# A change to a kernel

A Trainium2 kernel in raw Bass. Each change is traced through the code before it is run; then its result is given, and at the end why.

## The inputs

From the reference program:

~~~python
D_MODEL = 1024
BATCH = 1
SEQ = 512
DEPTH = 2
DEC_BATCH = 8
DEC_SEQ = 8
PAST_LEN = 4096
PAGE_SIZE = 128
N_META = 16
RET_HEADS = 4
RET_DK = 256
RET_DV = 512
RET_QK = RET_HEADS * RET_DK
RET_V = RET_HEADS * RET_DV
CHUNK = 128
ROPE_BASE = 10000.0
LRU_WIDTH = 1536
LRU_BLOCKS = 16
LRU_BLOCK = LRU_WIDTH // LRU_BLOCKS
CONV_W = 4
LRU_C = 8.0
EPS = 1e-6
SPLIT_IDX = (RET_QK,
             2 * RET_QK,
             2 * RET_QK + RET_V,
             2 * RET_QK + 2 * RET_V,
             2 * RET_QK + 2 * RET_V + LRU_WIDTH,
             2 * RET_QK + 2 * RET_V + 2 * LRU_WIDTH,
             2 * RET_QK + 2 * RET_V + 2 * LRU_WIDTH + D_MODEL)
IN_COLS = 2 * RET_QK + 2 * RET_V + 2 * LRU_WIDTH + 2 * D_MODEL
kernel_name = "hybrid_retention_rglru_meta_step"
_drawn_inputs = setup_inputs
def setup_inputs(seed: int = 0) -> dict:
    key = jax.random.key(seed)
    ks = jax.random.split(key, 24)
    f32 = jnp.float32
    a0 = jax.random.uniform(ks[12], (DEPTH, LRU_WIDTH), f32, 0.9, 0.999)
    return {
        "x_prompt": jax.random.normal(ks[0], (BATCH, SEQ, D_MODEL), f32),
        "x_sample": jax.random.normal(ks[1], (DEC_BATCH, DEC_SEQ, D_MODEL), f32),
        "state_ret": 0.3 * jax.random.normal(ks[2], (DEPTH, DEC_BATCH, RET_HEADS, RET_DK, RET_DV), f32),
        "state_conv": jax.random.normal(ks[3], (DEPTH, DEC_BATCH, CONV_W - 1, LRU_WIDTH), f32),
        "state_rglru": 0.5 * jax.random.normal(ks[4], (DEPTH, DEC_BATCH, LRU_WIDTH), f32),
        "meta_tokens": jax.random.normal(ks[5], (N_META, D_MODEL), f32),
        "ln_gain": 1.0 + 0.02 * jax.random.normal(ks[6], (DEPTH, D_MODEL), f32),
        "w_in": jax.random.normal(ks[7], (DEPTH, D_MODEL, IN_COLS), f32) * D_MODEL ** -0.5,
        "conv_w": jax.random.normal(ks[8], (DEPTH, CONV_W, LRU_WIDTH), f32) * CONV_W ** -0.5,
        "conv_b": 0.01 * jax.random.normal(ks[9], (DEPTH, LRU_WIDTH), f32),
        "w_r": jax.random.normal(ks[10], (DEPTH, LRU_BLOCKS, LRU_BLOCK, LRU_BLOCK), f32) * LRU_BLOCK ** -0.5,
        "b_r": 0.01 * jax.random.normal(ks[11], (DEPTH, LRU_WIDTH), f32),
        "w_i": jax.random.normal(ks[13], (DEPTH, LRU_BLOCKS, LRU_BLOCK, LRU_BLOCK), f32) * LRU_BLOCK ** -0.5,
        "b_i": 0.01 * jax.random.normal(ks[14], (DEPTH, LRU_WIDTH), f32),
        "lru_lambda": jnp.log(a0) - jnp.log1p(-a0),
        "gn_gain": 1.0 + 0.02 * jax.random.normal(ks[15], (DEPTH, RET_V), f32),
        "w_a": jax.random.normal(ks[16], (DEPTH, RET_V, D_MODEL), f32) * RET_V ** -0.5,
        "w_b": jax.random.normal(ks[17], (DEPTH, LRU_WIDTH, D_MODEL), f32) * LRU_WIDTH ** -0.5,
        "w_o": jax.random.normal(ks[18], (DEPTH, D_MODEL, D_MODEL), f32) * D_MODEL ** -0.5,
        "final_gain": 1.0 + 0.02 * jax.random.normal(ks[19], (D_MODEL,), f32),
    }
def setup_inputs(seed=0):
    import zlib
    import numpy as np
    out = dict(_drawn_inputs(seed))
    spreads = {}
    factors = {'b_r': 23.056, 'b_i': 8.0, 'gn_gain': 6.314, 'final_gain': 8.029}
    for name, (base, spread) in spreads.items():
        noise = np.random.default_rng([zlib.crc32(name.encode()), seed]).standard_normal(out[name].shape)
        drawn = base * np.exp(spread * noise) if base else spread * noise
        out[name] = __import__('jax').numpy.asarray(drawn.astype(out[name].dtype))
    for name, factor in factors.items():
        out[name] = (out[name] * factor).astype(out[name].dtype)
    return out
~~~

## The kernel

This version passes the check below. Parts that the changes do not touch are left out, as marked.

~~~python
import concourse.bass as bass
from concourse import mybir
from contextlib import ExitStack
import numpy as np
D_MODEL, DEPTH, SEQ, N_META = 1024, 2, 512, 16
DEC_BATCH, DEC_SEQ, PAST_LEN = 8, 8, 4096
HEADS, DK, DV = 4, 256, 512
LRU, LRU_BLOCK, CONV_W, LRU_C = 1536, 96, 4, 8.0
EPS, ROPE_BASE = 1e-6, 10000.0
P = 128
TP = N_META + SEQ
TS = DEC_BATCH * DEC_SEQ
# ... lines 13 to 22 left out
RING = 4
# ... lines 24 to 92 left out
        decay[h] = np.where(x >= 0, np.exp(log_g[h] * np.maximum(x, 0)), 0) * scale
        d = r[None, :] - r[:, None]
        ok = (d >= 0) & (seq[None, :] == seq[:, None])
        c[:TAIL, C_D4 + h * TAIL:C_D4 + (h + 1) * TAIL] = np.where(ok, np.exp(log_g[h] * np.maximum(d, 0)), 0) * scale
        for j in range(4):
            c[:, C_KD + h * TB + j] = np.exp(log_g[h] * (TP - 1 - P * j - p)) * scale
        c[:TAILP, C_KD + h * TB + 4] = np.exp(log_g[h] * (TAILP - 1 - r[:TAILP])) * scale
        c[TAILP:TAIL, C_KD + h * TB + 4] = np.exp(log_g[h] * (DEC_SEQ - 1 - (r[TAILP:] - TAILP) % DEC_SEQ)) * scale
        c[:, C_GQ + h * DEC_SEQ:C_GQ + (h + 1) * DEC_SEQ] = np.exp(log_g[h] * (np.arange(DEC_SEQ) + 1))
        decay[h][:, LATE:] = np.exp(log_g[h] * (np.arange(LATE, TP) - (TP - 1)))
        c[:, C_G8 + h] = np.exp(log_g[h] * DEC_SEQ)
    c[:, C_ID:C_ID + P] = np.eye(P)
    decay[HEADS] = decay[0]
    return c, decay
class Phase:
    def __init__(self, before, passes, units, jobs):
        ring = [name for name, _ in jobs if name[0] != "apart"]
        self.passes, self.units, self.count = passes, units, len(ring)
        self.job0, self.unit0, self.full0 = before
        self.index, self.ends, self.nth = {name: n for n, name in enumerate(ring)}, {}, {}
        full = done = 0
        for name, ends in jobs:
            self.ends[name] = ends
            if ends:
                done += ends
            else:
                full += 1
            self.nth[name] = done if ends else full
        self.full = full
        assert done == units and len(ring) % RING == 0 and units % RING == 0
        self.after = (self.job0 + passes * len(ring), self.unit0 + passes * units, self.full0 + passes * full)
def halves(name, ends):
    return [((name, 0), 0), ((name, 1), ends)]
def phases():
    r = []
    for t in range(4):
        r += halves(("proj", t), 1)
    r += [(("apart", u), 1) for u in range(3)] + [(("v", j), j // 3) for j in range(4)]
    for t in range(8, 11):
        slot = [(("grown", t - 8, i), 0) for i in range(2)]
        if t == 8:
            r += halves(("proj", t), 1) + slot
        elif t == 9:
            r += [((("proj", t), 0), 0)] + slot + [((("proj", t), 1), 1)]
        else:
            r += [((("proj", t), 0), 0)]
        if t == 9:
            r += [(("score", n), 0) for n in range(len(SCORE_JOBS))]
    r += [(("inner", j), 0) for j in range(4)] + [((("proj", 10), 1), 1)]
    r += [(("oT", c), 0) for c in range(4)] + [((("proj", 11), 0), 0), (("oT", 4), 0), ((("proj", 11), 1), 1)]
    for m in range(0, 8, 2):
        r += [((("wa", m + i), n), n * i) for n in range(2) for i in range(2)]
    l = []
    for g in range(2):
        def apart(which):
            return [(("apart", g, which, gate, n), 0) for gate in range(2) for n in range(2)]
        for t in range(5):
            l += halves(("proj", g, t), 1)
        l += apart(0) + halves(("proj", g, 5), 1) + apart(1)
        for gate in range(2):
            l += halves(("gate", g, 3, gate), 0)
        l += apart(2)
    four = [x for t in range(4) for x in halves(("proj", t), 1)]
    b = []
    for m in range(8):
        b += halves(("wb", m), (12 * (m + 1)) // 8 - (12 * m) // 8)
    out = {}
    at = (0, 0, 0)
    for name, passes, units, jobs in (("R", HEADS, 16, r), ("L", 2, 12, l), ("GA", 2, 4, four), ("B", 1, 12, b),
                                      ("O", 2, 4, four)):
        out[name] = Phase(at, passes, units, jobs)
        at = out[name].after
    return out, at
PH, (JOBS_LAYER, UNITS_LAYER, FULL_LAYER) = phases()
UNITS = DEPTH * UNITS_LAYER
B_AT = PH["B"].unit0
TILE_PAIRS = KT // 2
PRODUCTS = 7
PART_UNITS = TILE_PAIRS * PRODUCTS
PART_RING = 2 * RING
# ... lines 173 to 179 stand in the diff
    l, at = divmod(u, UNITS_LAYER)
    return (at + PART_RING // 4 * ((l + (at >= B_AT)) % 2)) % RING
def part_place(n):
    return n // PRODUCTS * PRODUCTS + LOAD_ORDER.index(n % PRODUCTS)
def part_slot(l, n):
    return (part_place(n) + RING * l) % PART_RING
def stored(u):
    l, at = divmod(u, UNITS_LAYER)
    return l * STORED_LAYER + (at if at < B_AT else at + KT)
assert PART_UNITS % PART_RING == RING and UNITS_LAYER % RING == 0 and B_AT % RING == 0
def trunk(nc, x_in, w_units, gate_w, packs, final_gain, consts, decay, state_ret,
          y_out, ret_p, ret_s, conv_out, h_out):
    f32, f32r = mybir.dt.float32, mybir.dt.float32r
    ALU, ACT = mybir.AluOpType, mybir.ActivationFunctionType
    MUL, ADD, SUB = ALU.mult, ALU.add, ALU.subtract
    ds = bass.ds
    ctx = ExitStack()
    with ctx:
        top = [nc.sbuf_base]
        def keep(name, shape, dt=f32):
            at = (top[0] + 31) // 32 * 32
            top[0] = at + int(np.prod(shape[1:])) * 4
            return nc.alloc_sbuf_tensor_at(name, shape, dt, offset=at)
        def alias(name, of_offset, shape, dt=f32):
            return nc.alloc_sbuf_tensor_at(name, shape, dt, offset=of_offset)
        xn_hi, xn_lo = keep("xn_hi", [P, KT, T], f32r), keep("xn_lo", [P, KT, T], f32r)
        w_hi = keep("w_hi", [P, RING, 1024], f32r)
        top[0] = (top[0] + 31) // 32 * 32
        w_raw = alias("w_raw", top[0], [P, RING, 1024])
        w_lo = keep("w_lo", [P, RING, 1024], f32r)
        acc = keep("acc", [P, KT, T])
        cst = keep("cst", [P, C_W])
        dec = keep("dec", [P, TP])
        lp = keep("lp", [P, L_W])
        fgain = keep("fgain", [P, KT])
        gn_half = keep("gn_half", [P, HEADS * 4])
        lam_c, lam_nc = keep("lam_c", [P, LT]), keep("lam_nc", [P, LT])
        tiny = keep("tiny", [P, 6, LT])
        conv_new = keep("conv_new", [P, LT, SEQS, 3])
        h_new = keep("h_new", [P, LT, SEQS])
        minus_half = keep("minus_half", [P, 8])
        eps = minus_half[:, TB:TB + 1]
        h_first = keep("h_first", [P, DEC_BATCH])
        spare = keep("spare", [P, 8])
        ones = keep("ones", [P, P])
        region = (top[0] + 31) // 32 * 32
        def place(plan, start):
            at, out = start, {}
            for name, shape, dt in plan:
                at = (at + 31) // 32 * 32
                out[name] = (at, nc.alloc_sbuf_tensor_at(name, shape, dt, offset=at))
                at += int(np.prod(shape[1:])) * 4
            assert at <= nc.sbuf_usable_end, (at, nc.sbuf_usable_end)
            return out
        R = place([("qk", [P, 4, T], f32), ("qk_hi", [P, 4, T], f32r), ("vo", [P, TB * 512], f32),
                   ("vtok_lo", [P, TB, DV], f32r), ("vtok_hi", [P, TB, DV], f32r),
                   ("ktok", [P, TB, DK], f32), ("ktok_hi", [P, TB, DK], f32r),
                   ("kst", [P, 2, DK], f32r), ("vst", [P, 2, DV], f32r), ("kst3", [P, DK], f32r),
                   ("sc", [P, SC_W], f32), ("sc_hi", [P, SC_W], f32r),
                   ("qt", [P, 2, 2 * P], f32), ("qt_hi", [P, 2, 2 * P], f32r), ("qx", [P, 2, QUAD], f32),
                   ("stats", [P, TB, 6], f32), ("mv", [P, TB, 2], f32),
                   ("rstd_gn", [P, TB], f32),
                   ("zz", [P, 4, T], f32), ("qz", [P, 2, DEC_BATCH * QUAD], f32), ("S", [P, S_RING, 2, DV], f32)], region)
        qk, vo, vtok_lo, vtok_hi, ktok, ktok_hi, kst, vst, kst3, sc, sc_hi, zz, qz, S = (
            R[n][1] for n in ("qk", "vo", "vtok_lo", "vtok_hi", "ktok", "ktok_hi", "kst", "vst", "kst3",
                              "sc", "sc_hi", "zz", "qz", "S"))
        assert R["qk_hi"][0] == R["qk"][0] + 4 * T * 4
        qk_lohi = alias("qk_lohi", R["qk"][0], [P, 2, 4, T], f32r)
        qk_lo, qk_hi = qk_lohi[:, 0, :, :], qk_lohi[:, 1, :, :]
        ktok_lo = alias("ktok_lo", R["ktok"][0], [P, TB, DK], f32r)
        sc_lo = alias("sc_lo", R["sc"][0], [P, SC_W], f32r)
        oa = alias("oa", R["qk"][0], [P, 4, T])
        oa_lo = alias("oa_lo", R["qk"][0], [P, 4, T], f32r)
        oa_hi = alias("oa_hi", R["qk_hi"][0], [P, 4, T], f32r)
        rot = alias("rot", R["zz"][0], [P, 2, T])
        so_far = []
        for stage, n in enumerate(("qk", "qk_hi")):
            so_far.append((alias(f"sofar_hi{stage}", R[n][0], [P, 2, DV], f32r),
                           alias(f"sofar_lo{stage}", R[n][0] + 2 * DV * 4, [P, 2, DV], f32r)))
        s512 = alias("s512", R["qk"][0], [P, 2, DV])
        tails = alias("tails", R["ktok"][0], [P, DV])
        assert 4 * DV <= 4 * T
        Sp = alias("Sp", R["sc"][0], [P, 2, DV])
        assert 2 * DV <= 2 * SC_W
        qt, qt_hi, qx = R["qt"][1], R["qt_hi"][1], R["qx"][1]
# ... lines 265 to 268 left out
        Lr = place([("ob", [P, LT, T], f32), ("xpad", [P, 3, XPAD], f32), ("ct", [P, 624], f32),
# ... lines 270 to 280 left out
        Mr = place([("ob_hi", [P, LT, T], f32r), ("xT", [P, KT, T], f32)], Lr["xpad"][0])
# ... lines 282 to 292 left out
        Nr = place([("sq", [P, 2, T], f32), ("sqs", [P, KT // 2, T], f32)], region)
        sq, sqs = (Nr[n][1] for n in ("sq", "sqs"))
        assert region + (2 + KT // 2) * T * 4 <= R["vo"][0]
        Xr = place([("xg_hi", [P, KT, T], f32r), ("xg_lo", [P, KT, T], f32r)], R["vo"][0])
# ... lines 297 to 311 left out
        pair = [ctx.enter_context(nc.psum_tensor(f"bank{i}", [P, 2 * 512], f32)) for i in range(RING // 2)]
        pair += [ctx.enter_context(nc.psum_tensor(n, [P, 2 * 512], f32)) for n in ("sums", "last")]
        bank = [pair[i // 2][:, i % 2 * 512:i % 2 * 512 + 512] for i in range(RING)]
# ... lines 315 to 322 left out
        unit_in = [sem(f"unit_in{i}") for i in range(RING)]
        unit_hi, unit_lo, unit_done = sem("unit_hi"), sem("unit_lo"), sem("unit_done")
        psum_full = sem("psum_full")
        bank_free = [sem(f"bank_free{i}") for i in range(RING)]
# ... lines 327 to 367 left out
        part_in = [sem(f"part_in{i}") for i in range(PART_RING)]
        s1_in, s3_in = [sem("s1_in0"), sem("s1_in1")], [sem("s3_in0"), sem("s3_in1")]
        part_sum, part_hi, part_lo, part_done = sem("part_sum"), sem("part_hi"), sem("part_lo"), sem("part_done")
# ... lines 371 to 383 left out
        def psum_of(ph, name):
            return bank[PH[ph].index[name] % RING]
        def freed(ph, name):
            return bank_free[PH[ph].index[name] % RING]
        def wait_bank(eng, ph, l, it, name):
            p = PH[ph]
            n = p.index[name]
            eng.wait_ge(bank_free[n % RING], l * (JOBS_LAYER // RING) + it * (p.count // RING)
                        + ((p.job0 + n) // RING + 1))
# ... lines 393 to 398 left out
            return sum(each[:n]) + sum(1 for j in range(k + 1) if j % GROUP[n])
        def is_value(u):
            at = u % UNITS_LAYER
            return at < HEADS * 16 and 4 <= at % 16 < 8
        def arrived(u):
            return 16 * sum(2 if is_value(n) else 1 for n in range(u + 1) if slot(n) == slot(u))
        def unit_of(ph, l, it, i):
            p = PH[ph]
            return l * UNITS_LAYER + it * p.units + p.unit0 + i
        def part_arrived(l, n):
            return 16 * sum(1 for m in range(l + 1) for k in range(PART_UNITS)
                            if (m < l or part_place(k) <= part_place(n)) and part_slot(m, k) == part_slot(l, n))
        def part_of(tile, l, n):
            at = part_slot(l, n)
            return tile[:, at // 2, at % 2 * 4 * P:at % 2 * 4 * P + 4 * P]
        def v_bank(j):
            return psum_of("R", ("v", j)) if j < 4 else v_last
        def split_hi(act, ph, l, it, i):
            u = unit_of(ph, l, it, i + AHEAD)
            if u >= UNITS:
                return
            act.wait_ge(unit_in[slot(u)], arrived(u))
            act.activation(w_hi[:, slot(u), :], w_raw[:, slot(u), :], ACT.Copy).then_inc(unit_hi, 1)
        def split_lo(dve, ph, l, it, i):
            u = unit_of(ph, l, it, i + AHEAD)
            if u >= UNITS:
                return
            dve.wait_ge(unit_hi, u + 1)
            dve.tensor_tensor(w_lo[:, slot(u), :], w_raw[:, slot(u), :], w_hi[:, slot(u), :].bitcast(f32),
                              SUB).then_inc(unit_lo, 1)
        block = ctx.enter_context(nc.Block())
        @block.sync
        def _(sp):
            def load_x(n):
                a, b = LOADS[n]
                sp.dma_start(acc[:, a:b, :].rearrange("p k t -> p (k t)"), x_in[:, a * T:b * T])\
                    .then_inc(x_init[n], 16)
            def load_unit(i):
                sp.dma_start(w_raw[:, i, :], w_units[i]).then_inc(unit_in[i], 16)
            load_x(0)
            sp.dma_start(w_raw[:, 0, 0:4 * P], w_units[0][:, 0:4 * P]).then_inc(first_in, 16)
            load_x(1)
            load_x(2)
            sp.dma_start(w_raw[:, 0, 4 * P:8 * P], w_units[0][:, 4 * P:8 * P]).then_inc(unit_in[0], 16)
            load_x(3)
            load_unit(1)
            load_x(4)
            sp.dma_start(cst[:, 0:C_D4], consts[:, 0:C_D4]).then_inc(trig_in, 16)
            load_unit(2)
            sp.dma_start(cst[:, C_D4:C_W], consts[:, C_D4:C_W]).then_inc(const_in, 16)
            load_unit(3)
            sp.dma_start(fgain[:, :], final_gain).then_inc(const_in, 16)
            sp.wait_ge(zero_ready, 1)
            sp.dma_start(k_scr[:, 3], kst3[0:TAIL, :].bitcast(f32)).then_inc(scr_in, 16)
            for n in range(2):
                sp.dma_start(v_scr[:, 3, :, n * DK:n * DK + DK], kst3[0:TAIL, :].bitcast(f32)).then_inc(vscr_in, 16)
            def key_rows(hh):
                sp.wait_ge(ktok_ready, hh + 1)
                if hh:
                    sp.wait_ge(st_in, hh * 64)
                for n, src in enumerate((ktok_hi, ktok_lo, ktok_hi)):
                    sp.dma_start(k_scr[:, n], src[0:TAIL, 4, :].bitcast(f32)).then_inc(scr_in, 16)
            def key_stack(hh):
                if hh % HEADS == 0:
                    sp.wait_ge(zero_ready, hh // HEADS + 1)
                sp.wait_ge(scr_in, 16 + hh * 48 + 48)
                sp.dma_start(kst[:, :, :].bitcast(f32), stacked(k_scr)).then_inc(st_in, 16)
                sp.dma_start(kst3[0:STACK * TAILP, :].bitcast(f32), k_scr[0:2].rearrange("s p r e -> (s p r) e"))\
                    .then_inc(st_in, 16)
            def value_rows(hh):
                sp.wait_ge(vth_ready, hh * TB + 1)
                for n in range(2):
                    sp.dma_start(v_scr[:, n], vtok_hi[0:TAIL, 4, :].bitcast(f32)).then_inc(vscr_in, 16)
                sp.wait_ge(v_tail_ready, hh + 1)
                sp.dma_start(v_scr[:, 2], vtok_lo[0:TAIL, 4, :].bitcast(f32)).then_inc(vscr_in, 16)
            def value_stack(hh):
                sp.wait_ge(vscr_in, 32 + hh * 48 + 48)
                sp.dma_start(vst[:, :, :].bitcast(f32), stacked(v_scr)).then_inc(st_in, 16)
                sp.dma_start(vst3[0:STACK * TAILP, :].bitcast(f32), v_scr[0:2].rearrange("s p r e -> (s p r) e"))\
                    .then_inc(st_in, 16)
            def stacked(scr):
                return scr[2:10].rearrange("(g q) p r e -> (q p r) g e", g=2)
            def load_parts(l):
                taken_by = [n // PRODUCTS * PRODUCTS + LOAD_ORDER[n % PRODUCTS] for n in range(PART_UNITS)]
                for place, n in enumerate(taken_by):
                    if place < PART_RING:
                        sp.wait_ge(unit_done, l * UNITS_LAYER + B_AT - RING + place // 2 + 1)
                    else:
                        sp.wait_ge(part_done, l * PART_UNITS + taken_by[place - PART_RING] + 1)
                    m, k = PART_FROM[n % PRODUCTS]
                    sp.dma_start(part_of(w_raw, l, n), w_units[l * STORED_LAYER + B_AT + n // PRODUCTS * 2 + m]
                                 [:, k * 4 * P:k * 4 * P + 4 * P]).then_inc(part_in[part_slot(l, n)], 16)
            for u in range(RING, UNITS):
                l, at = u // UNITS_LAYER, u % UNITS_LAYER
                if at == B_AT:
                    load_parts(l)
                if B_AT <= at < B_AT + RING:
                    sp.wait_ge(part_done, l * PART_UNITS + PART_UNITS - 2 * (B_AT + RING - at) + 2)
                else:
                    sp.wait_ge(unit_done, u + 1 - RING)
                if is_value(u):
                    n = at % 16 - 4
                    for i in range(2):
                        k = 2 * n + i
                        sp.dma_start(w_raw[:, slot(u), i * DV:i * DV + DV].rearrange("p (c w) -> p c w", c=4),
                                     w_units[stored(u) - n:stored(u) - n + 4, :, k * P:k * P + P]
                                     .rearrange("c p w -> p c w")).then_inc(unit_in[slot(u)], 16)
                else:
                    sp.dma_start(w_raw[:, slot(u), :], w_units[stored(u)]).then_inc(unit_in[slot(u)], 16)
                if at < HEADS * 16:
                    hh = l * HEADS + at // 16
                    if at % 16 == 9:
                        key_rows(hh)
                    elif at % 16 == 10:
                        value_rows(hh)
                        key_stack(hh)
                        value_stack(hh)
            for n, (a, b) in enumerate(cut(DEPTH - 1)):
                for k in range(0, KT, 2):
                    sp.wait_ge(y_ready, n * (KT // 2) + k // 2 + 1)
                    sp.dma_start(y_out.rearrange("p (k t) -> p k t", k=KT)[:, k:k + 2, a:b], yT[:, k:k + 2, a:b])\
                        .then_inc(y_stored, 16)
            sp.wait_ge(y_stored, 16 * KT)
        @block.gpsimd
        def _(pool):
            pool.memset(eps[:, :], EPS)
            pool.memset(minus_half[:, 0:TB], -0.5)
            pool.drain().then_inc(eps_ready, 1)
            pool.wait_ge(x_init[len(LOADS) - 1], 16)
            pool.dma_start(lp[:, KT:L_W], packs[0][:, KT:L_W]).then_inc(lp_in, 16)
            pool.dma_start(dec[:, :], decay[0]).then_inc(dec_in, 16)
            def power(tiles, rows, n):
                pool.wait_ge(var_ready, n)
                pool.tensor_tensor(rstd_gn[0:rows, tiles], mv[0:rows, tiles, 1], minus_half[0:rows, tiles],
                                   ALU.pow).then_inc(rsd_ready, 1)
            for l in range(0, DEPTH):
                if l >= 1:
                    pool.wait_ge(x_ready, l * KT)
                pool.memset(qx[:, :, :], 0.0).then_inc(qz_clear, 1)
                pool.memset(qz[:, :, :], 0.0).then_inc(qz_clear, 1)
                pool.memset(kst3[:, :].bitcast(f32), 0.0)
                pool.drain().then_inc(zero_ready, 1)
                if l == 0:
                    pool.wait_ge(std_ready, 2)
                for h in range(0, HEADS):
                    hh = l * HEADS + h
                    def uses(slot):
                        return len(range(slot, DEC_BATCH, S_RING))
                    def load_state(n):
                        s, b = n % S_RING, ORDER[n]
                        src = state_ret[ds(l, 1), b, ds(h, 1), :].rearrange("l h (c p) e -> p (l h c) e", c=2)
                        pool.dma_start(S[:, s, :, :], src).then_inc(s_in[s], 16)
                    def store_state(n):
                        s, b = n % S_RING, ORDER[n]
                        dst = ret_s[ds(l, 1), b, ds(h, 1), :].rearrange("l h (c p) e -> p (l h c) e", c=2)
                        pool.dma_start(dst, S[:, s, :, :]).then_inc(s_out[s], 16)
                    for n in range(S_RING):
                        load_state(n)
                    if h == 0:
                        for k in range(KT):
                            pool.wait_ge(xnh_ready, l * KT + k + 1)
                            apart(pool)
                            pool.tensor_tensor(xn_lo[:, k, :], xnf[:, k % 2, :], xn_hi[:, k, :].bitcast(f32), SUB)\
                                .then_inc(xn_ready, 1)
                        pool.drain()
                    pool.wait_ge(ktok_ready, hh + 1)
                    pool.memset(vst3[STACK * TAILP:P, :].bitcast(f32), 0.0)
                    pool.drain().then_inc(rest_ready, 1)
                    for pair in range(S_RING // PAIRED):
                        pool.wait_ge(s_upd, hh * (DEC_BATCH // PAIRED) + (pair + 1))
                        apart(pool)
                        for n in range(pair * PAIRED, pair * PAIRED + PAIRED):
                            store_state(n)
                        for n in range(pair * PAIRED, pair * PAIRED + PAIRED):
                            pool.wait_ge(s_out[n], (hh * uses(n) + 1) * 16)
                            apart(pool)
                            load_state(n + S_RING)
                    power(slice(0, 4), P, hh * 2 + 1)
                    power(slice(4, 5), P, hh * 2 + 2)
                    pool.wait_ge(on_ready, hh * 2 + 2)
                    for k in range(3):
# ... lines 580 to 608 left out
                def mixes(g):
                    gg = l * GROUPS + g
                    pool.wait_ge(gw_free, l * 6 + g + 2)
                    for tiles_done, parts in ((2, ((0, 0, 96, 128), (0, 1, 0, 96), (1, 1, 64, 128))), (3, ((1, 2, 0, 64),))):
                        for which, ready in enumerate((xch_ready, xcl_ready)):
# ... lines 614 to 635 left out
                for two in range(TILE_PAIRS):
                    for part, (m, k), landed in ((S1, (1, 1), s1_in), (S3, (0, 0), s3_in)):
                        n = two * PRODUCTS + part
                        pool.wait_ge(part_in[part_slot(l, n)], part_arrived(l, n))
                        pool.dma_start(part_of(w_raw, l, n), w_units[l * STORED_LAYER + B_AT + 2 * two + m]
# ... lines 641 to 657 left out
        def _(act):
# ... lines 659 to 705 left out
            for l in range(0, DEPTH):
# ... lines 707 to 711 left out
                for h in range(0, HEADS):
# ... lines 713 to 789 left out
                    for k, piece in enumerate(pieces(l)):
# ... lines 791 to 808 left out
                def xb(it, g, t):
# ... lines 810 to 816 left out
                    for n, (a, b) in enumerate(HALVES):
# ... lines 818 to 838 left out
                def tanh_zl(it, g, t):
# ... lines 840 to 846 left out
                    for n, (a, b) in enumerate(cut(l)):
# ... lines 848 to 851 left out
                def gates(it, g, which):
                    for gate, (dst, bias) in enumerate(((rr, L_BR), (ii, L_BI))):
                        if which == 3:
                            name = (("gate", g, 3, gate), 1)
                            both = pair[PH["L"].index[name] % RING // 2]
# ... lines 857 to 928 left out
                def part_high(two, part):
                    n = two * PRODUCTS + part
                    if part == S1:
                        act.wait_ge(s1_in[two % 2], 16 * (l * (TILE_PAIRS // 2) + two // 2 + 1))
                    elif part == S3:
                        act.wait_ge(s3_in[two % 2], 16 * (l * (TILE_PAIRS // 2) + two // 2 + 1))
                    elif part in (S2, S4):
                        act.wait_ge(part_sum, (l * TILE_PAIRS + two) * 2 + (1 if part == S2 else 2))
# ... lines 937 to 944 left out
                def keep_sum(two, product, ps, to, ready):
                    act.wait_ge(part_done, l * PART_UNITS + two * PRODUCTS + product + 1)
# ... lines 947 to 957 left out
                part_high(0, A11)
                part_high(0, S1)
# ... lines 960 to 963 left out
                part_high(0, S2)
                part_high(0, A12)
# ... lines 966 to 969 left out
                for two in range(TILE_PAIRS):
                    x, more = bank[two % 2], two + 1 < TILE_PAIRS
                    keep_sum(two, A11, x, 0, snap1_ready)
                    keep_sum(two, S1, bank[2], 1, snap5_ready)
                    part_high(two, S3)
                    keep_sum(two, S2, x, 2, snapu_ready)
                    part_high(two, S4)
                    part_high(two, A22)
# ... lines 978 to 980 left out
                    if more:
                        part_high(two + 1, A11)
# ... lines 983 to 987 left out
                    if more:
                        part_high(two + 1, S1)
# ... lines 990 to 992 left out
                    if more:
                        part_high(two + 1, S2)
                        part_high(two + 1, A12)
# ... lines 996 to 999 left out
                    act.wait_ge(part_done, l * PART_UNITS + two * PRODUCTS + A22 + 1)
# ... lines 1001 to 1032 left out
            for n, (a, b) in enumerate(cut(DEPTH - 1)):
# ... lines 1034 to 1042 left out
        def _(dve):
# ... lines 1044 to 1049 left out
            for i in range(RING):
# ... lines 1051 to 1068 left out
            for n, (a, b) in enumerate(LOADS):
# ... lines 1070 to 1086 left out
            for l in range(0, DEPTH):
# ... lines 1088 to 1113 left out
                for h in range(0, HEADS):
# ... lines 1115 to 1155 left out
                    for i in range(11):
                        turn = rot_k if h == 0 and i == 3 else rot
                        if i < 4:
                            at = i // 2 * 2
                            for n, (a, b) in enumerate(cut(l) if i < 2 else HALVES):
# ... lines 1161 to 1246 left out
                        if i == 7:
                            for n, j in enumerate(VALUE_ORDER[1:]):
# ... lines 1249 to 1370 left out
                    for two in range(KT // 2):
                        for n, (a, b) in enumerate(cut(l)):
# ... lines 1373 to 1433 left out
                def silu(it, g, t):
                    gg = l * GROUPS + it * 2 + g
                    for n, (a, b) in enumerate(cut(l)):
# ... lines 1437 to 1532 left out
                def part_low(two, part):
                    n = two * PRODUCTS + part
                    dve.wait_ge(part_hi, l * PART_UNITS + n + 1)
                    dve.tensor_tensor(part_of(w_lo, l, n), part_of(w_raw, l, n), part_of(w_hi, l, n).bitcast(f32),
                                      SUB).then_inc(part_lo, 1)
                def part_add(two, part, other):
                    n, m = two * PRODUCTS + part, two * PRODUCTS + other
                    dve.wait_ge(part_in[part_slot(l, n)], part_arrived(l, n))
                    if other == S1:
# ... lines 1542 to 1545 left out
                def both_sums(two, product, ps, kept, ready, to, tile, a, b):
                    dve.wait_ge(part_done, l * PART_UNITS + two * PRODUCTS + product + 1)
# ... lines 1548 to 1569 left out
                part_low(0, A11)
                part_add(0, S2, S1)
                part_low(0, S1)
                right_low(2, mix2_lo[:, :, 0:wide], of_right(mix2), mix2_hi[:, :, 0:wide])
                part_add(0, S4, S2)
                part_low(0, S2)
                part_low(0, A12)
                right_low(3, edge_lo[:, :, 0:wide], of_right(edge), edge_hi[:, :, 0:wide])
                for two in range(TILE_PAIRS):
# ... lines 1579 to 1583 left out
                    part_low(two, S3)
                    part_low(two, S4)
                    both_sums(two, A12, bank[3], 0, snap1_ready, c11_ready, 2 * two, a0, b0)
                    part_low(two, A22)
                    both_sums(two, S3, x, 1, snap5_ready, c22_ready, 2 * two + 1, a1, b1)
                    if more:
                        part_low(two + 1, A11)
                    else:
                        split_lo(dve, "B", l, 0, 0 - AHEAD)
                    both_sums(two, S4, bank[2], 2, snapu_ready, c12_ready, 2 * two, a1, b1)
                    if more:
                        part_add(two + 1, S2, S1)
                        part_low(two + 1, S1)
                        part_add(two + 1, S4, S2)
                        part_low(two + 1, S2)
                        part_low(two + 1, A12)
# ... lines 1600 to 1615 left out
                for m in range(KT):
                    for n, (a, b) in enumerate(cut(l)):
# ... lines 1618 to 1690 left out
        def _(pe):
# ... lines 1692 to 1714 left out
            def project_first(ph, l, it, ready, first=0, left=None, sums_at=None, behind=3, parted=False):
                x_hi, x_lo = left or (xn_hi, xn_lo)
                columns = cut(l)
                for step in range(KT + behind):
                    if step == sums_at:
                        square_sums(l)
                    for i, k in ((first, step), (first + 1, step - behind)):
# ... lines 1722 to 1727 left out
                        for n, (a, b) in enumerate(columns):
# ... lines 1729 to 1759 left out
            for l in range(0, DEPTH):
                for h in range(0, HEADS):
# ... lines 1762 to 1850 left out
                    for n, parts in enumerate(SCORE_JOBS):
# ... lines 1852 to 1881 left out
                    def inner(i):
                        name = ("inner", i)
                        wait_bank(pe, "R", l, h, name)
                        for n, (j, at) in enumerate(INNER[i]):
# ... lines 1886 to 1940 left out
                    for two in range(KT // 2):
                        i = 12 + two
                        wait_unit("R", l, h, i)
                        for n, (a, b) in enumerate(cut(l)):
# ... lines 1945 to 1959 left out
                def gates(it, g, which):
# ... lines 1961 to 1964 left out
                    for gate in range(2):
# ... lines 1966 to 1970 left out
                        for n, (a, b) in enumerate(HALVES):
# ... lines 1972 to 1996 left out
                def product(two, part, ps, x_hi, x_lo, start):
                    n = two * PRODUCTS + part
                    pe.wait_ge(part_lo, l * PART_UNITS + n + 1)
# ... lines 2000 to 2007 left out
                    ins.then_inc(part_done, 1)
# ... lines 2009 to 2013 left out
                for two in range(TILE_PAIRS):
# ... lines 2015 to 2020 left out
                    product(two, A11, x, xn_hi[:, 0:4, a0:b0], xn_lo[:, 0:4, a0:b0], True)
# ... lines 2022 to 2026 left out
                    product(two, S1, y, diff_hi[:, :, 0:wide], diff_lo[:, :, 0:wide], True)
# ... lines 2028 to 2030 left out
                    product(two, S2, x, mix2_hi[:, :, 0:wide], mix2_lo[:, :, 0:wide], False)
# ... lines 2032 to 2035 left out
                    product(two, A12, z, xn_hi[:, 4:KT, a0:b0], xn_lo[:, 4:KT, a0:b0], True)
# ... lines 2037 to 2039 left out
                    product(two, S3, x, edge_hi[:, :, 0:wide], edge_lo[:, :, 0:wide], False)
                    pe.wait_ge(snap5_ready, pairs + 1)
                    product(two, S4, y, xn_hi[:, 4:KT, a1:b1], xn_lo[:, 4:KT, a1:b1], False)
# ... lines 2043 to 2045 left out
                    product(two, A22, x, xn_hi[:, 0:4, a1:b1], xn_lo[:, 0:4, a1:b1], False)
# ... lines 2047 to 2109 left out
def gate_blocks(w_r, w_i):
    out = np.zeros((DEPTH, GROUPS, P, 2, len(PAIRS), P), w_r.dtype)
    for gate, w in enumerate((w_r, w_i)):
        for l in range(DEPTH):
            for g in range(GROUPS):
# ... lines 2115 to 2117 left out
                for q, (o, k) in enumerate(PAIRS):
# ... lines 2119 to 2132 left out
    for at, name in ((L_CB, "conv_b"), (L_BR, "b_r"), (L_BI, "b_i"), (L_LAM, "lru_lambda")):
# ... lines 2134 to 2167 left out
~~~

## The check

Each version is built for the chip and then run in the instruction-level simulator with its race detector on. The run must end, and the outputs must be finite and agree with the reference within bounds. A version can fail by a data race, a semaphore race, a deadlock, NaN or inf, wrong values, a read of memory that it has not written, or a refusal by the build. The simulator fills memory that was never written with NaN and refuses most reads of bytes that still belong to an earlier tile.

## Change 1, to the kernel above

~~~diff
--- before.py
+++ after.py
@@ -173,7 +173,7 @@
 STORED_LAYER = UNITS_LAYER + KT
 A11, S1, S2, A12, S3, S4, A22 = range(PRODUCTS)
 PART_FROM = ((0, 0), (1, 0), (0, 0), (0, 1), (1, 0), (0, 1), (1, 1))
-LOAD_ORDER = (A11, S1, S2, S3, A12, S4, A22)
+LOAD_ORDER = (A11, S1, S2, S3, S4, A12, A22)
 OB_HIGH = ((0, 1, 2), (3, 4, 5), (6, 7, 8), (9,))
 OB_LOW = ((), (0, 1, 2, 3), (4, 5, 6), (7, 8, 9))
 def slot(u):
~~~

### Trace

1. The diff has one hunk. `LOAD_ORDER` goes from (A11, S1, S2, S3, A12, S4, A22) to (A11, S1, S2, S3, S4, A12, A22), in numbers (0,1,2,4,3,5,6) to (0,1,2,4,5,3,6). It feeds `part_place`, `part_slot`, `part_arrived`, `part_of` and `taken_by`. It therefore touches the places of parts in `w_raw`/`w_hi`/`w_lo`, and the semaphores `part_in` and `part_done`. No shape or bank changes.

2. Is the permutation used consistently? The old order was its own inverse; the new one is a 3-cycle, so a mixed-up direction would show. `part_place` uses `LOAD_ORDER.index(n % PRODUCTS)`: A12 (3) gives 5, S3 (4) gives 3, S4 (5) gives 4. `taken_by` uses `LOAD_ORDER[n % PRODUCTS]`: place 3 gives 4, place 4 gives 5, place 5 gives 3. These are inverses, so the DMA for a place lands in the slot its consumers name. This closes.

3. Can the loads deadlock? From place 8 on the queue waits `part_done` for `taken_by[place - PART_RING] + 1`. Place 8 (S1 of pair 1) waits for A11 of pair 0, place 9 for S1, place 10 (S3) for S2, place 11 (S4) for S3 (count 5), place 12 (A12) for S4 (count 6), place 13 (A22) for A12 (count 4), place 14 (A11 of pair 2) for A22. Each awaited product belongs to the earlier pair, whose parts are all at lower places. ACT and DVE ask for A12 of pair 1 only after `part_high(two, S4)` and `part_low(two, S4)`, so the S4 product of pair 0 does not depend on it. No cycle is found.

4. Do the arrival counts hold? `part_arrived` compares `part_place(k) <= part_place(n)` among parts of one slot, and two loads of one slot are eight places apart, separated by the `part_done` wait. `part_add(two + 1, S4, S2)` waits on S4's own `part_in`; S2's slot is reloaded only after the S2 product. This closes too.

5. What follows the parts? After `load_parts(l)` the four units at `B_AT <= at < B_AT + RING` wait for `l * PART_UNITS + PART_UNITS - 2 * (B_AT + RING - at) + 2`. With `PART_UNITS` = 28 the layer-0 counts are 22, 24, 26 and 28. These constants do not consult `LOAD_ORDER`.

6. Which slots do they take? `slot(u)` for l = 0, with `B_AT % RING == 0`, is (at + 2) % 4: units 0 to 3 of B take slots 2, 3, 0, 1. A unit slot covers two part slots (`at // 2`). The last places 20 to 27 use part slots 4, 5, 6, 7, 0, 1, 2, 3.
   - Unit 0, slot 2: places 20 and 21, n = 20 and 21; needs 22, has 22.
   - Unit 1, slot 3: places 22 and 23, n = 22 and 23; needs 24, has 24.
   - Unit 2, slot 0: places 24 and 25. In the old order n = 25 (S3) and 24 (A12); needs 26. In the new order n = 25 (S3) and 26 (S4); needs 27, has 26.
   - Unit 3, slot 1: places 26 and 27, now n = 24 and 27; needs 28, has 28.

7. Does the missing count matter, given that the DMA writes only `w_raw`? `w_raw = alias("w_raw", top[0], ...)` is followed by `w_lo = keep("w_lo", ...)` at the same aligned offset, so they are the same bytes. `part_low` puts S4's low half there, and the product waits for `part_lo` and reads the split weights on the tensor engine. The product's body is left out, but `part_lo` is its printed gate.

8. Does another wait order the DMA behind product 26? The sync queue's earlier waits are 22 and 24, and the largest in `load_parts` is for place 27, i.e. product at place 19 (n = 17 or 19 at most). Count 26 means S3 of pair 3 is complete; S4 is the next product. Nothing orders the 1024-column load of slot 0 with S4's read of columns 512 to 1023. The Trainium skill's architecture page says engines run in parallel and are ordered only through semaphores.

9. Layer 1 rotates both mappings by the same half ring, so the fault recurs.

10. Forecast: slot mapping, arrival counts and load waits survive; the handover to unit 2 of B is one product short. The overwrite of S4's `w_lo` bytes is unordered on every schedule and is met in layer 0, before any output comparison. A data race is expected.

Verdict before the run: it fails with a data race (chance of passing: 4 in 100).

### Result

The version failed with a data race.

~~~text
RaceCondition: Single-core race (core 0)
WRITE(w_raw_52) without proper synchronization with prior op READ(w_lo_53) which is PE instruction #5424, but this WRITE is only synchronized with PE instructions through #5422. The current op is SDMA packets on HWDGE queue of SP (qSPDynamicHW) engines 0,1,2,3,4,5,6,7,8,9,10,11,12,13,14,15 (#194 on engine 0).
Prior Instruction I-15082 :  PE Matmult out=[dt.float32@bank1_set:[[1024, 128], [1, 296]]] in=[dt.float32r@xn_hi_49_set+2664:[[4736, 128], [1, 296]], dt.float32r@w_lo_53_set+512:[[4096, 128], [1, 128]]] start_tensor_calc=False stop_tensor_calc=False tile_size=(128, 128) tile_position=(0, 0) 
Current Instruction I-482 :  SP DMACopy wait:S[part_done]>=26 out=[dt.float32@w_raw_52_set:[[4096, 128], [1, 1024]]] in=[dt.float32@in_w_units_set+13893632:[[1024, 128], [1, 1024]]] queue=qSPDynamicHW mode=Copy oob_is_err=True cce_op=AluOpType.bypass single_packet=False ant_dge_precooked=True  update:S[unit_in0]+=16
~~~

## Trying a fix

Step 6 found it: the DMA is unit 2 of B, waiting `part_done` >= 26 and writing all 1024 columns of slot 0 in `w_raw`. The prior PE read, `w_lo` from byte offset 512, lies in S4 (n = 26), so the wait must reach 27.

~~~diff
--- before.py
+++ after.py
@@ -494,5 +494,7 @@
                     load_parts(l)
                 if B_AT <= at < B_AT + RING:
-                    sp.wait_ge(part_done, l * PART_UNITS + PART_UNITS - 2 * (B_AT + RING - at) + 2)
+                    place = PART_UNITS - 2 * (B_AT + RING - at)
+                    last = max(k // PRODUCTS * PRODUCTS + LOAD_ORDER[k % PRODUCTS] for k in (place, place + 1))
+                    sp.wait_ge(part_done, l * PART_UNITS + last + 1)
                 else:
                     sp.wait_ge(unit_done, u + 1 - RING)
~~~

The four waits of a layer become 22, 24, 27 and 28, each the largest product of its slot's two parts plus one. The load of unit 2 then follows the S4 product, in both layers. The risk is a wait cycle if a left-out split of unit 2 stood before work S4 needs; the printed calls for S4 and `snap5_ready` come earlier, so that is unlikely. The order inside `load_parts` already closes. Chance of passing: 90 in 100.

The patched version passed the check.

The run passes with the load order of change 1 kept and all four hand-over waits of a layer computed from `LOAD_ORDER`; the patched version was not run on a chip. This cures the fault: unit 2 waits one product more, which its slot needs, and the other three counts stay. The cause's "byte offset 512" is false: the offset counts elements, since a row is 4096. The forecast's remark on splits of unit 2 guessed at left-out lines; the pass shows no wait cycle.

## Why change 1 failed

The deciding rule is arithmetic in the code: a wait that frees two places must exceed the highest product number in them. In the earlier order the two places of unit 2 held S3 and A12 (25 and 24), so the fixed constant was enough. A chip would be exposed too: the Trainium skill's architecture page says engines order only through semaphores, so raw weights could replace the low half mid-product; that outcome was not run.

The trace in hindsight. The forecast was right. Step 6 decided it and step 7 supplied the shared bytes.

Step 8 has a false detail: "the largest in `load_parts` is for place 27, i.e. product at place 19 (n = 17 or 19 at most)". Place 19 holds A12, n = 17, count 18. The largest wait is for place 26, on place 18, S4 with n = 19, count 20. It is still below 27, so the finding stands.

Step 7 rested on the left-out body of `product`; the message settles that S4's matmul reads those bytes. The patched version keeps the new order and passes, which supports steps 2 to 4.

To carry over. When a load order of ring parts is permuted, recheck every later wait that frees places of the ring, including waits with constants that never mention the order table. Unless another wait already orders the reuse, the count must be at least the highest consumer number in those places plus one.
